# GLA output RMS norm: per-token scale computed on a partition-broadcast sum of squares instead of a statistics row and a diagonal matmul

A Trainium2 kernel in raw Bass, reviewed for correctness before it was run.

## The reference

~~~python
import jax, jax.numpy as jnp
from jax import lax
import numpy as np
D_MODEL = 2048
BATCH = 1
SEQ = 512
DEPTH = 1
ATTN_WIDTH = D_MODEL // 2
ATTN_HEAD_DIM = 128
ATTN_HEADS = ATTN_WIDTH // ATTN_HEAD_DIM
DILATED_PATTERNS = ((128, 1), (512, 4), (2048, 16))
ROPE_THETA = 500000.0
ROPE_DIM = ATTN_HEAD_DIM // 4
GLA_VALUE_WIDTH = D_MODEL - ATTN_WIDTH
GLA_KEY_WIDTH = GLA_VALUE_WIDTH // 2
GLA_HEADS = 4
GLA_DK = GLA_KEY_WIDTH // GLA_HEADS
GLA_DV = GLA_VALUE_WIDTH // GLA_HEADS
GLA_GATE_RANK = 16
GLA_GATE_NORMALIZER = 16.0
GLA_CHUNK = 64
IN_SPLITS = (ATTN_WIDTH, ATTN_WIDTH, ATTN_WIDTH,
             GLA_KEY_WIDTH, GLA_KEY_WIDTH, GLA_VALUE_WIDTH, GLA_VALUE_WIDTH,
             GLA_GATE_RANK, GLA_GATE_RANK)
IN_WIDTH = sum(IN_SPLITS)
D_FF = 5632
CONV_WIDTH = 3
EPS = 1e-6
kernel_name = "hymba_gla_dilated_attn_convglu_encoder"
def rmsnorm(x, g):
    xf = x.astype(jnp.float32)
    y = xf * lax.rsqrt(jnp.mean(xf * xf, axis=-1, keepdims=True) + EPS)
    return (y * g.astype(jnp.float32)).astype(x.dtype)
def apply_partial_rope(t):
    S = t.shape[1]
    pos = jnp.arange(S, dtype=jnp.float32)
    inv_freq = ROPE_THETA ** (-jnp.arange(0, ROPE_DIM, 2, dtype=jnp.float32) / ROPE_DIM)
    ang = pos[:, None] * inv_freq[None, :]
    cos = jnp.cos(ang)[None, :, None, :]
    sin = jnp.sin(ang)[None, :, None, :]
    tr = t[..., :ROPE_DIM].astype(jnp.float32)
    x1, x2 = tr[..., :ROPE_DIM // 2], tr[..., ROPE_DIM // 2:]
    rot = jnp.concatenate([x1 * cos - x2 * sin, x2 * cos + x1 * sin], axis=-1)
    return jnp.concatenate([rot.astype(t.dtype), t[..., ROPE_DIM:]], axis=-1)
def to_residues(t, d):
    B, S = t.shape[:2]
    rest = t.shape[2:]
    t = t.reshape((B, S // d, d) + rest)
    return jnp.swapaxes(t, 1, 2).reshape((B * d, S // d) + rest)
def from_residues(t, d, B):
    N, L = t.shape[:2]
    rest = t.shape[2:]
    t = t.reshape((B, d, L) + rest)
    return jnp.swapaxes(t, 1, 2).reshape((B, L * d) + rest)
def banded_attention(q, k, v, n_side):
    N, L, H, Dh = q.shape
    blk = n_side
    nb = -(-L // blk)
    Lp = nb * blk
    pad = Lp - L
    qb = jnp.pad(q, ((0, 0), (0, pad), (0, 0), (0, 0))).reshape(N, nb, blk, H, Dh)
    kp = jnp.pad(k, ((0, 0), (blk, pad + blk), (0, 0), (0, 0)))
    vp = jnp.pad(v, ((0, 0), (blk, pad + blk), (0, 0), (0, 0)))
    def key_blocks(t):
        return jnp.concatenate(
            [t[:, i * blk:i * blk + Lp].reshape(N, nb, blk, H, Dh) for i in range(3)], axis=2)
    kb, vb = key_blocks(kp), key_blocks(vp)
    s = jnp.einsum('nbqhd,nbkhd->nbhqk', qb, kb).astype(jnp.float32) * (Dh ** -0.5)
    qpos = jnp.arange(nb)[:, None] * blk + jnp.arange(blk)[None, :]
    kpos = jnp.arange(nb)[:, None] * blk - blk + jnp.arange(3 * blk)[None, :]
    qp_, kp_ = qpos[:, :, None], kpos[:, None, :]
    mask = (jnp.abs(kp_ - qp_) <= n_side) & (kp_ >= 0) & ((kp_ < L) | (kp_ == qp_))
    s = jnp.where(mask[None, :, None], s, -jnp.inf)
    m = jnp.max(s, axis=-1, keepdims=True)
    p = jnp.exp(s - m)
    den = jnp.sum(p, axis=-1, keepdims=True)
    lse = (m + jnp.log(den))[..., 0]
    p = p / den
    o = jnp.einsum('nbhqk,nbkhd->nbqhd', p.astype(vb.dtype), vb).reshape(N, Lp, H, Dh)[:, :L]
    lse = jnp.swapaxes(lse, 2, 3).reshape(N, Lp, H)[:, :L]
    return o, lse
def dilated_attention(q, k, v):
    B = q.shape[0]
    outs, lses = [], []
    for window, d in DILATED_PATTERNS:
        n_side = (window // 2) // d
        o, lse = banded_attention(to_residues(q, d), to_residues(k, d), to_residues(v, d), n_side)
        outs.append(from_residues(o, d, B).astype(jnp.float32))
        lses.append(from_residues(lse, d, B))
    w = jax.nn.softmax(jnp.stack(lses), axis=0)
    o = jnp.einsum('pbsh,pbshd->bshd', w, jnp.stack(outs))
    return o.astype(q.dtype)
def gla_chunked(q, k, v, g):
    B, S, H, K = q.shape
    V = v.shape[-1]
    C = GLA_CHUNK
    n = S // C
    q, k, v, g = (t.reshape(B, n, C, H, t.shape[-1]) for t in (q, k, v, g))
    b = jnp.cumsum(g, axis=2)
    b_ref = b[:, :, C // 2 - 1:C // 2]
    b_last = b[:, :, -1]
    a = jnp.einsum('bnihk,bnjhk->bnhij', q * jnp.exp(b - b_ref), k * jnp.exp(b_ref - b))
    a = jnp.where(jnp.tril(jnp.ones((C, C), dtype=bool)), a, 0.0)
    o_intra = jnp.einsum('bnhij,bnjhv->bnihv', a, v)
    q_in = q * jnp.exp(b)
    k_st = k * jnp.exp(b_last[:, :, None] - b)
    dec = jnp.exp(b_last)
    def step(state, xs):
        qc, kc, vc, dc = xs
        o = jnp.einsum('bihk,bhkv->bihv', qc, state)
        state = dc[..., None] * state + jnp.einsum('bjhk,bjhv->bhkv', kc, vc)
        return state, o
    xs = tuple(jnp.moveaxis(t, 1, 0) for t in (q_in, k_st, v, dec))
    _, o_inter = lax.scan(step, jnp.zeros((B, H, K, V), jnp.float32), xs)
    o = o_intra + jnp.moveaxis(o_inter, 0, 1)
    return o.reshape(B, S, H, V)
def hybrid_mixer(h, w_in, gf_up, gf_b, gb_up, gb_b, gla_norm_g, attn_norm_g, w_out):
    B, S, _ = h.shape
    f32 = jnp.float32
    proj = h @ w_in
    split_at = np.cumsum(IN_SPLITS)[:-1].tolist()
    aq, ak, av, gq, gk, gv, gr, zf, zb = jnp.split(proj, split_at, axis=-1)
    def heads(t, nh):
        return t.reshape(B, S, nh, -1)
    aq = apply_partial_rope(heads(aq, ATTN_HEADS))
    ak = apply_partial_rope(heads(ak, ATTN_HEADS))
    ao = dilated_attention(aq, ak, heads(av, ATTN_HEADS)).reshape(B, S, ATTN_WIDTH)
    ao = rmsnorm(ao, attn_norm_g)
    q = heads(gq, GLA_HEADS).astype(f32) * (GLA_DK ** -0.5)
    k = heads(gk, GLA_HEADS).astype(f32)
    v = heads(gv, GLA_HEADS).astype(f32)
    log_gf = jax.nn.log_sigmoid((zf @ gf_up + gf_b).astype(f32)) / GLA_GATE_NORMALIZER
    log_gb = jax.nn.log_sigmoid((zb @ gb_up + gb_b).astype(f32)) / GLA_GATE_NORMALIZER
    flip = lambda t: jnp.flip(t, axis=1)
    o_f = gla_chunked(q, k, v, heads(log_gf, GLA_HEADS))
    o_b = flip(gla_chunked(flip(q), flip(k), flip(v), flip(heads(log_gb, GLA_HEADS))))
    go = rmsnorm(o_f + o_b, gla_norm_g).astype(h.dtype)
    go = (go * jax.nn.silu(heads(gr, GLA_HEADS))).reshape(B, S, GLA_VALUE_WIDTH)
    return jnp.concatenate([ao, go], axis=-1) @ w_out
def conv_glu_ffn(h, w_gate, w_up, conv_w, conv_b, w_down):
    gate = h @ w_gate
    gate = lax.conv_general_dilated(
        gate, conv_w[:, None, :].astype(gate.dtype), window_strides=(1,),
        padding=((CONV_WIDTH // 2, CONV_WIDTH // 2),),
        dimension_numbers=('NWC', 'WIO', 'NWC'), feature_group_count=D_FF) + conv_b
    return (jax.nn.silu(gate) * (h @ w_up)) @ w_down
def setup_inputs(seed: int = 0) -> dict:
    key = jax.random.key(seed)
    ks = jax.random.split(key, 20)
    nrm = lambda k, shape, scale: jax.random.normal(k, shape, jnp.float32) * scale
    gain = lambda k, shape: 1.0 + 0.02 * jax.random.normal(k, shape, jnp.float32)
    L = DEPTH
    return {
        "x": jax.random.normal(ks[0], (BATCH, SEQ, D_MODEL), jnp.float32),
        "norm1_g": gain(ks[1], (L, D_MODEL)),
        "w_in": nrm(ks[2], (L, D_MODEL, IN_WIDTH), D_MODEL ** -0.5),
        "gf_up": nrm(ks[3], (L, GLA_GATE_RANK, GLA_KEY_WIDTH), GLA_GATE_RANK ** -0.5),
        "gf_b": nrm(ks[4], (L, GLA_KEY_WIDTH), 0.1),
        "gb_up": nrm(ks[5], (L, GLA_GATE_RANK, GLA_KEY_WIDTH), GLA_GATE_RANK ** -0.5),
        "gb_b": nrm(ks[6], (L, GLA_KEY_WIDTH), 0.1),
        "gla_norm_g": gain(ks[7], (L, GLA_DV)),
        "attn_norm_g": gain(ks[8], (L, ATTN_WIDTH)),
        "w_out": nrm(ks[9], (L, D_MODEL, D_MODEL), D_MODEL ** -0.5),
        "norm2_g": gain(ks[10], (L, D_MODEL)),
        "w_gate": nrm(ks[11], (L, D_MODEL, D_FF), D_MODEL ** -0.5),
        "w_up": nrm(ks[12], (L, D_MODEL, D_FF), D_MODEL ** -0.5),
        "conv_w": nrm(ks[13], (L, CONV_WIDTH, D_FF), CONV_WIDTH ** -0.5),
        "conv_b": nrm(ks[14], (L, D_FF), 0.02),
        "w_down": nrm(ks[15], (L, D_FF, D_MODEL), D_FF ** -0.5),
        "final_norm_g": gain(ks[16], (D_MODEL,)),
    }
def reference(x, norm1_g, w_in, gf_up, gf_b, gb_up, gb_b, gla_norm_g, attn_norm_g, w_out,
              norm2_g, w_gate, w_up, conv_w, conv_b, w_down, final_norm_g):
    h = x
    for l in range(DEPTH):
        h = h + hybrid_mixer(rmsnorm(h, norm1_g[l]), w_in[l], gf_up[l], gf_b[l], gb_up[l], gb_b[l],
                             gla_norm_g[l], attn_norm_g[l], w_out[l])
        h = h + conv_glu_ffn(rmsnorm(h, norm2_g[l]), w_gate[l], w_up[l], conv_w[l], conv_b[l], w_down[l])
    return rmsnorm(h, final_norm_g)
_drawn_inputs = setup_inputs
def setup_inputs(seed=0):
    import zlib
    import numpy as np
    out = dict(_drawn_inputs(seed))
    spreads = {}
    factors = {'gf_b': 5.427,
     'gb_b': 5.282,
     'gla_norm_g': 7.73,
     'attn_norm_g': 5.004,
     'norm2_g': 4.596,
     'conv_b': 6.678,
     'final_norm_g': 2.912}
    for name, (base, spread) in spreads.items():
        noise = np.random.default_rng([zlib.crc32(name.encode()), seed]).standard_normal(out[name].shape)
        drawn = base * np.exp(spread * noise) if base else spread * noise
        out[name] = __import__('jax').numpy.asarray(drawn.astype(out[name].dtype))
    for name, factor in factors.items():
        out[name] = (out[name] * factor).astype(out[name].dtype)
    return out
~~~

## The kernel before

This version passed the check below.

Parts that the change does not touch are left out, as marked.

~~~python
from contextlib import ExitStack
import concourse.bass as bass
import numpy as np
from concourse import mybir
F32 = mybir.dt.float32
F32R = mybir.dt.float32r
I32 = mybir.dt.int32
ALU = mybir.AluOpType
ACT = mybir.ActivationFunctionType
AX_X = mybir.AxisListType.X
P = 128
S = 512
D = 2048
ST = S // P
KT = D // P
EPS = 1e-6
AW = 1024
AH = 8
HD = AW // AH
ROPE = HD // 4
PATTERNS = ((128, 1), (512, 4), (2048, 16))
THETA = 500000.0
ASCALE = float(HD) ** -0.5
GH = 4
GK = 512
GV = 1024
DK = GK // GH
DV = GV // GH
RANK = 16
CH = 64
NC = S // CH
GSCALE = float(DK) ** -0.5
F = 5632
FT = F // P
G = 4
NG = FT // G
OFF_AQ, OFF_AK, OFF_AV = 0, AW, 2 * AW
OFF_GQ = 3 * AW
OFF_GK, OFF_GV = OFF_GQ + GK, OFF_GQ + 2 * GK
OFF_GR = OFF_GV + GV
OFF_Z = OFF_GR + GV
IN_W = OFF_Z + 2 * RANK
BLK = 512
KS = 2
SLAB = KS * BLK
NSL = KT // KS
IN_BLOCKS = [("gq", OFF_GQ, "f"), ("gk", OFF_GK, "f"), ("gv0", OFF_GV, "t"), ("gr0", OFF_GR, "f"),
# ... lines 48 to 50 left out
Z_SLABS = 2
Z_COL = IN_W - P
Z_KS = KT // Z_SLABS
IN0 = Z_SLABS
WG0 = IN0 + NSL * len(IN_BLOCKS)
HALF = NSL // 2
WA0 = WG0 + HALF * (D // BLK)
FF0 = WA0 + HALF * (D // BLK)
GROUP = 2 * NSL + 2 * (D // BLK)
RING = 3
START = {name: IN0 + NSL * b for b, (name, _, _) in enumerate(IN_BLOCKS)}
BANKS = {name: 1 + 4 * b for b, (name, _, _) in enumerate(IN_BLOCKS)}
def side_pieces():
    side = {}
    def put(n, piece, arg):
        side.setdefault(n, []).append((piece, arg))
    first = START["gv1"] - 11
    for hd in range(2 * GH):
        n = first + 4 * hd
        for k, piece in enumerate(("gate", "decay", "keys", "states_a", "states_b", "gla_out")):
            put(n + k, piece, hd)
        put(n, "gate_log", hd)
        if hd % 2:
            put(n + 6, "gla_norm", hd // 2)
            put(n + 7, "gla_scale", hd // 2)
    for b in range(2):
        for i, name in enumerate((f"aq{b}", f"ak{b}")):
            for m in range(4):
                put(START[name] + NSL + m, "rotate", (b, i, m))
    for h in range(AH):
        n = START["aq1"] - 3 + 6 * h if h < 4 else WG0 - 3 + 4 * (h - 4)
        for k, piece in enumerate(("scores", "pnorm", "ptrans", "pv")):
            put(n + k, piece, h)
    for i in range(HALF):
        put(START["av1"] + i + 1, "gla_cat", i)
    for i in range(2):
        put(WG0, "attn_cat", i)
    put(WA0 - 2, "attn_sum", 0)
    rank = {p: r for r, p in enumerate(("gla_scale", "gla_norm", "attn_cat", "gla_out", "gate", "states_a", "states_b", "gate_log",
                                         "keys", "decay", "pv"))}
    return {n: sorted(v, key=lambda x: rank.get(x[0], 99)) for n, v in side.items()}
SIDE = side_pieces()
NROWS = 2 * KT + AH + 2
G_N1, G_N2, G_AN, G_GN = 0, KT, 2 * KT, 2 * KT + AH
PCOLS = NROWS + 4 * FT
TAP = [NROWS + k * FT for k in range(3)]
CBIAS = NROWS + 3 * FT
TOEP = 2 * S - P
SCORE_ORDER = (1, 2, 3, 0)
def constant_tables():
    t = np.arange(P)
    same = (t[:, None] // CH) == (t[None, :] // CH)
    sums, masks = [], []
    for back in (False, True):
# ... lines 105 to 125 left out
def encoder_block(nc, x, norm1_g, w_in, gf_up, gf_b, gb_up, gb_b, gla_norm_g, attn_norm_g, w_out,
# ... lines 127 to 136 left out
    with ctx:
        def sem(name):
            return ctx.enter_context(nc.semaphore(name))
# ... lines 140 to 155 left out
        KB = 1024
# ... lines 157 to 182 left out
        offs = ar("offs", 80, [P, TOEP])
        sq = [ar(f"sq{i}", 84 + 4 * i, [P, S]) for i in range(2)]
        sqsum = ar("sqsum", 86, [P, S])
        hid = [ar("hid0", 56, [P, ST, BLK]), ar("hid1", 0, [P, ST, BLK]),
               ar("hid2", 32, [P, ST, BLK]), ar("hid3", 40, [P, ST, BLK])]
        act_hi = ar("act_hi", 16, [P, G, S], F32R)
        act_lo = ar("act_lo", 24, [P, G, S], F32R)
        cv = ar("cv", 64, [P, G, S])
        hn = [ar(f"hn{i}", at_kb, [P, ST, P]) for i, at_kb in enumerate((72, 74, 86, 88))]
        sqj = ar("sqj", 76, [P, BLK])
        gfin = ar("gfin", 78, [P, D])
        psum = [ctx.enter_context(nc.psum_tensor(name, [P, 4 * BLK], F32)) for name in ("dense", "side")]
        acc = [t[:, b * BLK:(b + 1) * BLK] for t in psum for b in range(4)]
        A, B = acc[:4], acc[4:]
        decays = psum[1][:, :].rearrange("p (t k c) -> p k t c", t=ST, k=4)
        SSQ, RSTD, SS2, MX, NMX, DEN, RDEN, DEC, ARSTD, ORSTD = 0, 4, 8, 24, 28, 32, 36, 40, 48, 52
        tab_in = sem("tab_in")
        offs_in = sem("offs_in")
        x_in = [sem(f"x_in{s}") for s in range(ST)]
        w_in_sem = [sem(f"w_landed{i}") for i in range(RING)]
        hi_done = sem("hi_done")
        lo_done = sem("lo_done")
        slab_done = sem("slab_done")
        bank_done = sem("bank_done")
        down_done = sem("down_done")
        hid_added = sem("hid_added")
        act_chain = sem("act_chain")
        dve_chain = sem("dve_chain")
        pool_init = sem("pool_init")
        pool_chain = sem("pool_chain")
        par_t = sem("par_t")
# ... lines 214 to 224 left out
        ghi_done = sem("ghi_done")
        g_done = sem("g_done")
        sums_done = sem("sums_done")
        decay_done = sem("decay_done")
        exp_done = sem("exp_done")
        keys_done = sem("keys_done")
        kst_t = sem("kst_t")
        kst_done = sem("kst_done")
        at_done = sem("at_done")
        at_masked = sem("at_masked")
        kv_done = sem("kv_done")
        kv_used = sem("kv_used")
        o_done = sem("o_done")
        o_saved = sem("o_saved")
        osq_done = sem("osq_done")
        osum_done = sem("osum_done")
        oinv_done = sem("oinv_done")
        orstd_done = sem("orstd_done")
        diag_done = sem("diag_done")
        obc_done = sem("obc_done")
        go_done = sem("go_done")
        in_act = sem("in_act")
        rope_done = sem("rope_done")
        score_done = sem("score_done")
        max_done = sem("max_done")
        p_exp = sem("p_exp")
        p_done = sem("p_done")
        p_turned = sem("p_turned")
        pt_act = sem("pt_act")
        pt_dve = sem("pt_dve")
        pv_done = sem("pv_done")
        sq_done = sem("sq_done")
        asum_done = sem("asum_done")
        ainv_done = sem("ainv_done")
        arstd_done = sem("arstd_done")
# ... lines 260 to 294 left out
        ORDER = [("gate", i) for i in range(NSL)] + [("down", i) for i in range(2 * (D // BLK))] \
            + [("up", i) for i in range(NSL)]
        FIRST = [w for w in ORDER if w[0] != "down"]
        LAST = [("down", k) for k in (0, 2, 1, 3, 4, 5, 6, 7)]
        PASSES = 2
        PT = ST // PASSES
# ... lines 301 to 330 left out
        def _(sp):
            def load(n0, src, g=0, step=0):
# ... lines 333 to 336 left out
                sp.dma_start(ksplit(raw[slot][:, :], c), src).then_inc(w_in_sem[slot], 16)
            sp.dma_start(ident, tables[:, 0:P]).then_inc(gain_in, 16)
            for src, r in ((norm1_g, G_N1), (norm2_g, G_N2), (attn_norm_g, G_AN), (gla_norm_g, G_GN)):
                k = src.shape[1] // P
# ... lines 341 to 360 left out
        def _(pool):
# ... lines 362 to 377 left out
            for i in range(2):
                pool.memset(at_m[i][:, :, :], 0.0).then_inc(pool_init, 1)
                pool.wait_ge(pool_init, 6 + i)
            pool.wait_ge(go_done, GH)
            pool.dma_start(offs[:, :], toep).then_inc(offs_in, 16)
            for h in range(AH):
# ... lines 384 to 386 left out
                else:
                    pool.wait_ge(sqsum_done, h)
                    pool.tensor_tensor(sqsum[:, :], sqsum[:, :], sq[h % 2][:, :], ALU.add).then_inc(sqsum_done, 1)
                if h == 3:
                    pool.wait_ge(x_ready, KT + 2 * GH)
                    for j in range(4):
                        pool.dma_start(hid[j][:, :, :], x_t[:, :, j * BLK:(j + 1) * BLK]).then_inc(hid_in[j], 16)
# ... lines 394 to 396 left out
            for p in range(PASSES):
                for j in range(3):
                    for m in range(PT):
                        pool.wait_ge(fsq_done, PT * (4 * p + j) + m + 1)
                        h = hid[j][:, PT * p + m, :]
                        pool.tensor_tensor(h, h, gfin[:, j * BLK:(j + 1) * BLK], ALU.mult).then_inc(gf_done, 1)
                        pool.wait_ge(gf_done, PT * (3 * p + j) + m + 1)
        n_tab = 16 * (3 + 4 + 4)
        IN_BANKS = 1 + 4 * len(IN_BLOCKS)
        OUT_BANKS = 4 * 2 * (D // BLK)
        DOWN_BANKS = 4 * (D // BLK)
        LAST_ADDED = OUT_BANKS + DOWN_BANKS * (NG - 1)
        @block.tensor
        def _(pe):
            def three(o, wh, wl, ah, al, first, last, weights_first):
# ... lines 412 to 414 left out
                return mm
            def slab(n0, wait, kind, banks, k0, first, last, free=None, inputs=(xT_hi, xT_lo)):
                slot = n0 % RING
                pe.wait_ge(lo_done, wait + 1)
# ... lines 419 to 439 left out
            def turn_tile(k, src, seq):
                if seq >= 4:
                    pe.wait_ge(x_ready, seq - 3)
                for s in range(ST):
                    mm = pe.transpose(B[k % 4][:, s * P:(s + 1) * P], src(s), ident)
                mm.then_inc(turned, 1)
            pe.wait_ge(xn_done, ST)
            pe.wait_ge(par_done, 1)
            def turn_x(k):
                turn_tile(k, lambda s: xin[s][:, k * P:(k + 1) * P], k)
            for k in range(4):
                turn_x(k)
            def gate(hd):
                h, d = divmod(hd, 2)
                if hd == 0:
                    pe.wait_ge(sums_done, 1)
                    pe.wait_ge(in_act, 1)
                    pe.wait_ge(par_done, 2)
                if hd >= 3:
                    pe.wait_ge(go_done, (hd - 1) // 2)
                w = small[64:P, d * GK + h * DK:d * GK + (h + 1) * DK]
                for t in range(ST):
                    mm = pe.matmul(B[0][:, t * P:(t + 1) * P], zrope[64:P, t * P:(t + 1) * P], w, start=True, stop=True)
                mm.then_inc(gate_pre, 1)
            def decay(hd):
                d = hd % 2
                pe.wait_ge(g_done, hd + 1)
                if hd:
                    pe.wait_ge(kv_used, 2 * hd)
                for t in (2, 3, 0, 1):
                    if hd and t < 2:
                        pe.wait_ge(o_saved, 2 * (hd - 1) + t + 1)
                    c = slice(t * P, (t + 1) * P)
                    pe.matmul(B[t][:, 0:3 * P], g_hi[:, c], sums[d], start=True, stop=False)
                    mm = pe.matmul(B[t][:, 0:3 * P], g_lo[:, c], sums[d], start=False, stop=True)
                mm.then_inc(decay_done, 1)
# ... lines 476 to 484 left out
            def states(hd, part):
                h, d = divmod(hd, 2)
                if part == 0:
                    pe.wait_ge(kst_done, hd + 1)
                    pe.wait_ge(in_act, BANKS[f"gv{h // 2}"] + 4)
                    if d == 0 and h:
                        pe.wait_ge(oinv_done, h)
                else:
                    pe.wait_ge(kv_used, 2 * hd + 1)
# ... lines 494 to 500 left out
                mm.then_inc(kv_done, 1)
            def gla_out(hd):
                h, d = divmod(hd, 2)
                pe.wait_ge(at_masked, hd + 1)
                pe.wait_ge(kv_used, 2 * hd + 2)
                if hd + 1 < 2 * GH:
                    pe.wait_ge(g_done, hd + 2)
                for v in range(2):
                    for t in range(ST):
                        c = slice(t * P, (t + 1) * P)
                        pe.matmul(B[v][:, c], gv[:, t, h * DV + v * P:h * DV + (v + 1) * P],
                                  at_m[d][:, t, :], start=(t == 0), stop=False, skip_group_check=True)
                    for c in range(NC - 1):
                        c = c if d else c + 1
                        mm = pe.matmul(B[v][:, c * CH:(c + 1) * CH], state[:, c, v * P:(v + 1) * P],
                                       e[2][:, c * CH:(c + 1) * CH], start=False, stop=True, skip_group_check=True)
                    mm.then_inc(o_done, 1)
            def gla_norm(h):
                pe.wait_ge(osq_done, h + 1)
                nxt = 2 * h + 2
                if nxt < 2 * GH:
                    pe.wait_ge(exp_done, nxt + 1)
                for v in range(2):
                    for t in range(ST):
                        mm = pe.matmul(B[3][:, t:t + 1], osq[:, v, t * P:(t + 1) * P], ones[:, 0:1],
                                       start=(v == 0 and t == 0), stop=(v == 1), skip_group_check=True)
                mm.then_inc(osum_done, 1)
            def gla_scale(h):
                pe.wait_ge(diag_done, h + 1)
                if h + 1 < GH:
                    pe.wait_ge(kst_done, 2 * h + 3)
                pe.matmul(B[0][:, :], ones[:, :], osq[:, 0, :], start=True, stop=True).then_inc(obc_done, 1)
            def scores(h):
                b, hh = divmod(h, 4)
                pe.wait_ge(rope_done, 8 * b + 4 + hh + 1)
                if h == 0:
                    pe.wait_ge(go_done, GH)
                else:
                    pe.wait_ge(pt_act, 2 * h)
                    pe.wait_ge(pt_dve, 2 * h)
                for t in SCORE_ORDER:
                    if h and t == 0:
                        pe.wait_ge(sq_done, h)
                        if h > 4:
                            pe.wait_ge(x_ready, KT + 2 * GH + h)
                    pe.matmul(B[t][:, :], qT[b][:, hh, t * P:(t + 1) * P], kT[b][:, hh, :], start=True, stop=True)\
                        .then_inc(score_done, 1)
            def ptrans(h):
# ... lines 549 to 555 left out
                pe.wait_ge(pt_act, 2 * h + 2)
                pe.wait_ge(pt_dve, 2 * h + 2)
                if hh == 0:
                    pe.wait_ge(in_act, BANKS[f"av{b}"] + 4)
                for j in range(ST):
                    mm = pe.matmul(B[0][:, :], vv[b][:, j, hh * HD:(hh + 1) * HD], probT[:, j, :],
                                   start=(j == 0), stop=(j == ST - 1))
                mm.then_inc(pv_done, 1)
            def attn_sum(_):
                pe.wait_ge(sqsum_done, AH)
                pe.wait_ge(pt_dve, 2 * AH)
                for t in range(ST):
                    mm = pe.matmul(B[1][:, t:t + 1], sqsum[:, t * P:(t + 1) * P], ones[:, 0:1], start=True, stop=True)
                mm.then_inc(asum_done, 1)
            pieces = {"gate": gate, "decay": decay, "keys": keys, "gla_out": gla_out, "gla_norm": gla_norm,
                      "gla_scale": gla_scale,
                      "states_a": lambda hd: states(hd, 0), "states_b": lambda hd: states(hd, 1),
                      "scores": scores, "ptrans": ptrans, "pv": pv, "attn_sum": attn_sum}
            for n in range(FF0):
                if n < IN0:
                    pe.wait_ge(lo_done, n + 1)
                    hi, lo = ksplit(w_hi[n][:, :], P), ksplit(w_lo[n][:, :], P)
                    for k in range(Z_KS):
                        kk = Z_KS * n + k
                        pe.wait_ge(x_ready, kk + 1)
                        if kk + 4 < KT:
                            turn_x(kk + 4)
                        mm = three(A[3][:, :], hi[:, k, :], lo[:, k, :], xT_hi[:, kk, :], xT_lo[:, kk, :],
                                   kk == 0, kk == KT - 1, True)
                    mm.then_inc(slab_done, 1)
                elif n < WG0:
# ... lines 587 to 681 left out
        def _(act):
            chain = [0]
            def link(ins):
                chain[0] += 1
                ins.then_inc(act_chain, 1)
                act.wait_ge(act_chain, chain[0])
            def split(n0, wait, g8):
# ... lines 689 to 693 left out
            act.wait_ge(par_t, 1)
            act.activation(par[:, 0:NROWS], B[0][:, 0:NROWS], ACT.Copy).then_inc(par_done, 1)
            for s in range(ST):
                act.wait_ge(x_in[s], 16)
# ... lines 698 to 715 left out
            def evac_in(n):
# ... lines 717 to 724 left out
                if name in ("av0", "aq1", "ak1", "av1"):
                    act.wait_ge(go_done, GH)
                for m in range(4):
                    if m == 3:
# ... lines 729 to 747 left out
                    act.activation(dst, src, fn, scale=scale).then_inc(in_act, 1)
            def gate(hd):
                act.wait_ge(gate_pre, hd + 1)
                if hd:
# ... lines 752 to 770 left out
                act.activation(stat[:, DEC:DEC + NC].rearrange("p (t c) -> p t c", t=ST), last, ACT.Exp)
                act.activation(tiles(e[3]), decays[:, 2], ACT.Exp).then_inc(exp_done, 1)
            def keys(hd):
                act.wait_ge(kst_t, hd + 1)
                act.activation(kst[:, :, :], B[0][:, :].rearrange("p (t k) -> p t k", k=P), ACT.Copy)\
                    .then_inc(kst_done, 1)
            def gla_out(hd):
                if hd % 2:
                    h = hd // 2
                    act.wait_ge(o_saved, 2 * (hd + 1))
                    for v in range(2):
                        ins = act.activation(osq[:, v, :], o_acc[:, v, :], ACT.Square)
                    ins.then_inc(osq_done, 1)
            def gla_norm(h):
                act.wait_ge(oinv_done, h + 1)
                act.activation(stat[:, ORSTD:ORSTD + ST], stat[:, ORSTD:ORSTD + ST], ACT.Sqrt).then_inc(orstd_done, 1)
            def scores(h):
                act.wait_ge(max_done, h + 1)
                for t in range(ST):
                    ins = act.activation(prob[:, t, :], prob[:, t, :], ACT.Exp, bias=stat[:, NMX + t:NMX + t + 1],
                                         accum_out=stat[:, DEN + t:DEN + t + 1])
                ins.then_inc(p_exp, 1)
            def ptrans(h):
                for j in (0, 2):
                    act.wait_ge(p_turned, 4 * h + j + 1)
                    act.activation(probT[:, j, :], B[j][:, :], ACT.Copy).then_inc(pt_act, 1)
            def pv(h):
                act.wait_ge(pv_done, h + 1)
                if h < 4:
                    act.activation(qT[0][:, h, :], B[0][:, :], ACT.Copy)
                else:
# ... lines 802 to 806 left out
            def gla_cat(i):
                act.wait_ge(slab_done, START["av1"] + i + 1)
                for c in (2 * i, 2 * i + 1):
                    act.activation(xT_hi[:, c, :], go[:, c, :], ACT.Copy).then_inc(xhi_done, 1)
            def attn_cat(i):
                act.wait_ge(slab_done, WG0)
                for h in (2 * i, 2 * i + 1):
                    act.activation(xT_hi[:, AH + h, :], qT[0][:, h, :], ACT.Copy, scale=par[:, G_AN + h:G_AN + h + 1])\
                        .then_inc(xhi_done, 1)
            def attn_sum(_):
                act.wait_ge(ainv_done, 1)
                act.activation(stat[:, ARSTD:ARSTD + ST], stat[:, ARSTD:ARSTD + ST], ACT.Sqrt).then_inc(arstd_done, 1)
            pieces = {"gate": gate, "decay": decay, "keys": keys, "gla_out": gla_out, "gla_norm": gla_norm,
                      "scores": scores, "ptrans": ptrans, "pv": pv, "gla_cat": gla_cat, "attn_cat": attn_cat,
                      "attn_sum": attn_sum}
            for n in range(FF0):
                if n:
                    split(n + 2, n + 2, 0)
                if n == IN0 + 2:
                    act.wait_ge(par_t, 2)
                    act.activation(par[:, NROWS:], B[0][:, NROWS:PCOLS], ACT.Copy).then_inc(par_done, 1)
                evac_in(n)
                for piece, arg in SIDE.get(n, ()):
                    if piece in pieces:
                        pieces[piece](arg)
                if n >= WA0 and (n - WA0) % HALF == HALF - 1:
                    j = (n - WA0) // HALF
                    for s in range(ST):
                        act.wait_ge(hid_added, OUT_BANKS // 2 + 4 * j + s + 1)
                        act.activation(sqj[:, :], hid[j][:, s, :], ACT.Square,
                                       accum_out=stat[:, SS2 + 4 * s + j:SS2 + 4 * s + j + 1]).then_inc(ssq_done, 1)
                        act.wait_ge(ssq_done, ST + 4 * j + s + 1)
            act.wait_ge(inv_done, ST + 1)
            act.activation(stat[:, RSTD:RSTD + ST], stat[:, RSTD:RSTD + ST], ACT.Sqrt).then_inc(rstd_done, 1)
            for k in range(4):
                tile_hi(k, G_N2, KT + k)
# ... lines 843 to 876 left out
            def final_squares(q):
                p, j = divmod(q, 4)
                for m in range(PT):
                    s = PT * p + m
                    act.wait_ge(hid_added, LAST_ADDED + PT * q + m + 1)
                    act.activation(sqj[:, :], hid[j][:, s, :], ACT.Square,
                                   accum_out=stat[:, SS2 + 4 * s + j:SS2 + 4 * s + j + 1]).then_inc(fsq_done, 1)
                    act.wait_ge(fsq_done, PT * q + m + 1)
            def final_scale(p):
                r = stat[:, RSTD + PT * p:RSTD + PT * (p + 1)]
                act.wait_ge(inv_done, ST + 1 + p + 1)
                act.activation(r, r, ACT.Sqrt).then_inc(rstd_done, 1)
                act.wait_ge(rstd_done, ST + 1 + p + 1)
                for j in range(2):
                    for m in range(PT):
                        s = PT * p + m
                        act.wait_ge(gf_done, PT * (3 * p + j) + m + 1)
                        act.activation(hid[j][:, s, :], hid[j][:, s, :], ACT.Copy,
                                       scale=stat[:, RSTD + s:RSTD + s + 1]).then_inc(fin_act, 1)
            for i, (_, k) in enumerate(LAST):
                if i + 2 < len(LAST):
# ... lines 898 to 906 left out
        def _(dve):
            chain = [0]
            def link(ins):
                chain[0] += 1
                ins.then_inc(dve_chain, 1)
                dve.wait_ge(dve_chain, chain[0])
            def split(n0, wait):
                slot = n0 % RING
                dve.wait_ge(hi_done, wait + 1)
                dve.tensor_tensor(w_lo[slot][:, :], raw[slot][:, :], w_hi[slot][:, :].bitcast(F32), ALU.subtract)\
                    .then_inc(lo_done, 1)
            def inverse(src, dst, width, waited):
                link(dve.tensor_scalar(dst, src, 1.0 / width, EPS, ALU.mult, ALU.add))
                dve.reciprocal(dst, dst).then_inc(waited, 1)
# ... lines 921 to 941 left out
            def rotate(arg):
# ... lines 943 to 950 left out
                link(dve.tensor_tensor(src, src, small[0:ROPE, 0:S], ALU.mult))
                dve.tensor_tensor(src, src, zrope[0:ROPE, :], ALU.add).then_inc(rope_done, 1)
            rotated = []
            def gate_log(hd):
                dve.wait_ge(l_done, hd + 1)
                dve.scalar_tensor_tensor(out=gt[:, :], in0=B[0][:, :], scalar=0.0,
# ... lines 957 to 960 left out
            def decay(hd):
# ... lines 962 to 964 left out
                for i, src in enumerate((gq, gk, gq, gk)):
                    ins = dve.tensor_tensor(e[i][:, :], e[i][:, :], src[:, h, :], ALU.mult)
                ins.then_inc(keys_done, 1)
            def keys(hd):
                d = hd % 2
# ... lines 970 to 973 left out
                for t in range(ST):
                    ins = dve.copy_predicated(at_m[d][:, t, :], mask, B[1][:, t * P:(t + 1) * P])
                ins.then_inc(at_masked, 1)
            def states(hd, part):
                d = hd % 2
                dve.wait_ge(kv_done, 2 * hd + part + 1)
                for i in range(4):
# ... lines 981 to 986 left out
                    elif step < NC - 1:
                        ins = dve.scalar_tensor_tensor(out=state[:, nxt, :], in0=state[:, c, :],
                                                       scalar=stat[:, DEC + c:DEC + c + 1], in1=kv,
                                                       op0=ALU.mult, op1=ALU.add)
                        if i == 3 or step == NC - 2:
                            ins.then_inc(kv_used, 1)
                            dve.wait_ge(kv_used, 2 * hd + part + 1)
                        else:
                            link(ins)
            def gla_out(hd):
                d = hd % 2
                for v in range(2):
                    dve.wait_ge(o_done, 2 * hd + v + 1)
                    if d == 0:
                        ins = dve.tensor_copy(o_acc[:, v, :], B[v][:, :])
                    else:
                        ins = dve.tensor_tensor(o_acc[:, v, :], o_acc[:, v, :], B[v][:, :], ALU.add)
                    ins.then_inc(o_saved, 1)
            def gla_norm(h):
                dve.wait_ge(osum_done, h + 1)
                inverse(B[3][:, 0:ST], stat[:, ORSTD:ORSTD + ST], DV, oinv_done)
                dve.wait_ge(orstd_done, h + 1)
                for t in range(ST):
                    ins = dve.tensor_scalar(osq[:, 0, t * P:(t + 1) * P], ident, stat[:, ORSTD + t:ORSTD + t + 1], None,
                                            ALU.mult)
                ins.then_inc(diag_done, 1)
            def gla_scale(h):
                dve.wait_ge(obc_done, h + 1)
                for v in range(2):
                    ins = dve.scalar_tensor_tensor(out=o_acc[:, v, :], in0=o_acc[:, v, :],
                                                   scalar=par[:, G_GN + v:G_GN + v + 1], in1=B[0][:, :],
                                                   op0=ALU.mult, op1=ALU.mult)
                link(ins)
                for v in range(2):
                    ins = dve.tensor_tensor(go[:, 2 * h + v, :], go[:, 2 * h + v, :], o_acc[:, v, :], ALU.mult)
                ins.then_inc(go_done, 1)
            def scores(h):
                if h == 0:
                    dve.wait_ge(offs_in, 16)
                for i, t in enumerate(SCORE_ORDER):
                    dve.wait_ge(score_done, 4 * h + i + 1)
                    x0 = S - P - t * P
                    ins = dve.tensor_tensor_reduce(out=prob[:, t, :], in0=B[t][:, :], in1=offs[:, x0:x0 + S],
                                                   scale=ASCALE, scalar=-3e38, op0=ALU.add, op1=ALU.max,
                                                   accum_out=stat[:, MX + t:MX + t + 1])
                link(ins)
                dve.tensor_scalar(stat[:, NMX:NMX + ST], stat[:, MX:MX + ST], -1.0, None, ALU.mult)\
                    .then_inc(max_done, 1)
            def pnorm(h):
                dve.wait_ge(p_exp, h + 1)
                link(dve.reciprocal(stat[:, RDEN:RDEN + ST], stat[:, DEN:DEN + ST]))
                for t in range(ST):
                    ins = dve.tensor_scalar(prob[:, t, :], prob[:, t, :], stat[:, RDEN + t:RDEN + t + 1], None, ALU.mult)
                ins.then_inc(p_done, 1)
            def ptrans(h):
                for j in (1, 3):
# ... lines 1043 to 1049 left out
            def pv(h):
                if h >= 4:
                    dve.wait_ge(xhi_done, KT + AH + h + 1)
                    dve.wait_ge(sq_done, h + 1)
                    dve.scalar_tensor_tensor(out=xT_lo[:, AH + h, :], in0=B[0][:, :],
                                             scalar=par[:, G_AN + h:G_AN + h + 1],
                                             in1=xT_hi[:, AH + h, :].bitcast(F32), op0=ALU.mult, op1=ALU.subtract)\
                        .then_inc(x_ready, 1)
            def attn_cat(i):
                for h in (2 * i, 2 * i + 1):
                    dve.wait_ge(xhi_done, KT + AH + h + 1)
                    dve.scalar_tensor_tensor(out=xT_lo[:, AH + h, :], in0=qT[0][:, h, :],
                                             scalar=par[:, G_AN + h:G_AN + h + 1],
                                             in1=xT_hi[:, AH + h, :].bitcast(F32), op0=ALU.mult, op1=ALU.subtract)\
                        .then_inc(x_ready, 1)
            def attn_sum(_):
                dve.wait_ge(asum_done, 1)
                inverse(B[1][:, 0:ST], stat[:, ARSTD:ARSTD + ST], AW, ainv_done)
            pieces = {"gate_log": gate_log, "decay": decay, "keys": keys, "gla_out": gla_out, "gla_norm": gla_norm,
                      "gla_scale": gla_scale,
                      "states_a": lambda hd: states(hd, 0), "states_b": lambda hd: states(hd, 1),
                      "scores": scores, "pnorm": pnorm, "ptrans": ptrans, "pv": pv, "gla_cat": gla_cat,
                      "attn_cat": attn_cat, "attn_sum": attn_sum, "rotate": rotate}
            for n in range(FF0):
                if n:
                    split(n + 2, n + 2)
                b, i = divmod(n - WG0, HALF)
                if n >= WG0 and i == HALF - 1:
                    j = b % 4
                    if b < 4:
                        dve.wait_ge(hid_in[j], 16)
                    for s in range(ST):
                        if s == 3:
                            dve.wait_ge(slab_done, n + 1)
                        else:
                            dve.wait_ge(bank_done, 3 * (len(IN_BLOCKS) + b) + s + 1)
                        h = hid[j][:, s, :]
                        if b < 4:
                            dve.tensor_tensor(h, h, A[s][:, :], ALU.add).then_inc(hid_added, 1)
                        else:
                            dve.wait_ge(arstd_done, 1)
                            dve.wait_ge(hid_added, 4 * (b - 4) + s + 1)
                            dve.scalar_tensor_tensor(out=h, in0=A[s][:, :], scalar=stat[:, ARSTD + s:ARSTD + s + 1],
                                                     in1=h, op0=ALU.mult, op1=ALU.add).then_inc(hid_added, 1)
                for piece, arg in SIDE.get(n, ()):
                    if piece in pieces:
# ... lines 1096 to 1104 left out
            def scale_tile(k):
# ... lines 1106 to 1108 left out
                for s in range(ST):
                    ins = dve.tensor_scalar(hn[k % 4][:, s, :], hid[j][:, s, c * P:(c + 1) * P],
                                            stat[:, RSTD + s:RSTD + s + 1], None, ALU.mult)
                ins.then_inc(hn_done, 1)
            def turned_lo(k):
                dve.wait_ge(xhi_done, 2 * KT + k + 1)
# ... lines 1115 to 1124 left out
            def ffn(order, n0, g, step):
                for i, (what, k) in enumerate(order):
# ... lines 1127 to 1136 left out
                    if what == "gate" and k == NSL - 1:
                        dve.wait_ge(gpar_done, g + 1)
                        for m in range(4):
                            dve.wait_ge(conv1, G * g + m + 1)
                            dve.scalar_tensor_tensor(out=cv[:, m, 1:S], in0=A[m][:, 0:S - 1],
                                                     scalar=gpar[:, 0, m:m + 1], in1=cv[:, m, 1:S],
                                                     op0=ALU.mult, op1=ALU.add).then_inc(conv_first, 1)
                            dve.wait_ge(conv_first, G * g + m + 1)
                            dve.scalar_tensor_tensor(out=cv[:, m, 0:S - 1], in0=A[m][:, 1:S],
                                                     scalar=gpar[:, 2, m:m + 1], in1=cv[:, m, 0:S - 1],
                                                     op0=ALU.mult, op1=ALU.add).then_inc(conv2, 1)
                    if what == "up" and k == NSL - 1:
                        for m in range(5):
                            if m < 4:
# ... lines 1151 to 1153 left out
                                else:
                                    dve.wait_ge(bank_done, bank_base(what, 0, g, step) + m + 1)
                                dve.tensor_tensor(cv[:, m, :], cv[:, m, :], B[m][:, :], ALU.mult).then_inc(act_done, 1)
                            if m:
                                dve.wait_ge(ahi_done, G * g + m)
                                dve.tensor_tensor(act_lo[:, m - 1, :], cv[:, m - 1, :],
                                                  act_hi[:, m - 1, :].bitcast(F32), ALU.subtract).then_inc(alo_done, 1)
                    if what == "down" and k % 2:
                        j = k // 2
                        banks = B if j % 2 == 0 else A
                        for s in range(ST):
# ... lines 1165 to 1168 left out
                            h = hid[j][:, s, :]
                            dve.tensor_tensor(h, h, banks[s][:, :], ALU.add).then_inc(hid_added, 1)
            ffn(FIRST, FF0, 0, 0)
            with dve.Fori(1, NG) as g:
# ... lines 1173 to 1178 left out
            def last_add(q):
                p, j = divmod(q, 4)
                for m in range(PT):
                    dve.wait_ge(down_done, PT * q + m + 1)
                    h = hid[j][:, PT * p + m, :]
                    dve.tensor_tensor(h, h, acc[PT * j + m][:, :], ALU.add).then_inc(hid_added, 1)
            def final_scale(p):
                dve.wait_ge(fsq_done, 4 * PT * (p + 1))
# ... lines 1187 to 1190 left out
                for j in (2, 3):
                    for m in range(PT):
                        s = PT * p + m
                        h, r = hid[j][:, s, :], stat[:, RSTD + s:RSTD + s + 1]
                        if j == 2:
                            dve.wait_ge(gf_done, PT * (3 * p + j) + m + 1)
                            dve.tensor_scalar(h, h, r, None, ALU.mult).then_inc(fin_done, 1)
                        else:
                            dve.scalar_tensor_tensor(out=h, in0=h, scalar=r, in1=gfin[:, 3 * BLK:4 * BLK],
                                                     op0=ALU.mult, op1=ALU.mult).then_inc(fin_done, 1)
            for i, (_, k) in enumerate(LAST):
                if i + 2 < len(LAST):
# ... lines 1203 to 1210 left out
_NAMES = ["x", "norm1_g", "w_in", "gf_up", "gf_b", "gb_up", "gb_b", "gla_norm_g", "attn_norm_g", "w_out",
          "norm2_g", "w_gate", "w_up", "conv_w", "conv_b", "w_down", "final_norm_g"]
def kernel(**inputs):
# ... lines 1214 to 1219 left out
    aps = [nc.dram_tensor(k, a.shape, mybir.dt.from_np(a.dtype), kind="ExternalInput").ap() for k, a in arrays.items()]
    out = nc.dram_tensor("out", inputs["x"].shape, F32, kind="ExternalOutput").ap()
# ... lines 1222 to 1225 left out
~~~

## The change

The change shortens the RMS norm at the end of each GLA head. VectorE first adds the two halves of the squared output, then one matmul with an all-ones matrix puts every token's sum of squares on all 128 partitions at once. The inverse and the square root then run in place on that broadcast tile, and `gla_scale` multiplies by it directly. This drops the diagonal build, the second matmul into `B[0]` and the waits and semaphores that protected it.

~~~diff
--- before.py
+++ after.py
@@ -70,8 +70,9 @@
         for k, piece in enumerate(("gate", "decay", "keys", "states_a", "states_b", "gla_out")):
             put(n + k, piece, hd)
         put(n, "gate_log", hd)
         if hd % 2:
+            put(n + 6, "gla_squares", hd // 2)
             put(n + 6, "gla_norm", hd // 2)
             put(n + 7, "gla_scale", hd // 2)
     for b in range(2):
         for i, name in enumerate((f"aq{b}", f"ak{b}")):
@@ -85,9 +86,9 @@
         put(START["av1"] + i + 1, "gla_cat", i)
     for i in range(2):
         put(WG0, "attn_cat", i)
     put(WA0 - 2, "attn_sum", 0)
-    rank = {p: r for r, p in enumerate(("gla_scale", "gla_norm", "attn_cat", "gla_out", "gate", "states_a", "states_b", "gate_log",
+    rank = {p: r for r, p in enumerate(("gla_scale", "gla_squares", "gla_norm", "attn_cat", "gla_out", "gate", "states_a", "states_b", "gate_log",
                                          "keys", "decay", "pv"))}
     return {n: sorted(v, key=lambda x: rank.get(x[0], 99)) for n, v in side.items()}
 SIDE = side_pieces()
 NROWS = 2 * KT + AH + 2
@@ -194,9 +195,9 @@
         psum = [ctx.enter_context(nc.psum_tensor(name, [P, 4 * BLK], F32)) for name in ("dense", "side")]
         acc = [t[:, b * BLK:(b + 1) * BLK] for t in psum for b in range(4)]
         A, B = acc[:4], acc[4:]
         decays = psum[1][:, :].rearrange("p (t k c) -> p k t c", t=ST, k=4)
-        SSQ, RSTD, SS2, MX, NMX, DEN, RDEN, DEC, ARSTD, ORSTD = 0, 4, 8, 24, 28, 32, 36, 40, 48, 52
+        SSQ, RSTD, SS2, MX, NMX, DEN, RDEN, DEC, ARSTD = 0, 4, 8, 24, 28, 32, 36, 40, 48
         tab_in = sem("tab_in")
         offs_in = sem("offs_in")
         x_in = [sem(f"x_in{s}") for s in range(ST)]
         w_in_sem = [sem(f"w_landed{i}") for i in range(RING)]
@@ -236,13 +237,12 @@
         kv_used = sem("kv_used")
         o_done = sem("o_done")
         o_saved = sem("o_saved")
         osq_done = sem("osq_done")
+        osq_added = sem("osq_added")
         osum_done = sem("osum_done")
         oinv_done = sem("oinv_done")
         orstd_done = sem("orstd_done")
-        diag_done = sem("diag_done")
-        obc_done = sem("obc_done")
         go_done = sem("go_done")
         in_act = sem("in_act")
         rope_done = sem("rope_done")
         score_done = sem("score_done")
@@ -454,10 +454,8 @@
                 if hd == 0:
                     pe.wait_ge(sums_done, 1)
                     pe.wait_ge(in_act, 1)
                     pe.wait_ge(par_done, 2)
-                if hd >= 3:
-                    pe.wait_ge(go_done, (hd - 1) // 2)
                 w = small[64:P, d * GK + h * DK:d * GK + (h + 1) * DK]
                 for t in range(ST):
                     mm = pe.matmul(B[0][:, t * P:(t + 1) * P], zrope[64:P, t * P:(t + 1) * P], w, start=True, stop=True)
                 mm.then_inc(gate_pre, 1)
@@ -515,22 +513,13 @@
                         mm = pe.matmul(B[v][:, c * CH:(c + 1) * CH], state[:, c, v * P:(v + 1) * P],
                                        e[2][:, c * CH:(c + 1) * CH], start=False, stop=True, skip_group_check=True)
                     mm.then_inc(o_done, 1)
             def gla_norm(h):
-                pe.wait_ge(osq_done, h + 1)
+                pe.wait_ge(osq_added, h + 1)
                 nxt = 2 * h + 2
                 if nxt < 2 * GH:
                     pe.wait_ge(exp_done, nxt + 1)
-                for v in range(2):
-                    for t in range(ST):
-                        mm = pe.matmul(B[3][:, t:t + 1], osq[:, v, t * P:(t + 1) * P], ones[:, 0:1],
-                                       start=(v == 0 and t == 0), stop=(v == 1), skip_group_check=True)
-                mm.then_inc(osum_done, 1)
-            def gla_scale(h):
-                pe.wait_ge(diag_done, h + 1)
-                if h + 1 < GH:
-                    pe.wait_ge(kst_done, 2 * h + 3)
-                pe.matmul(B[0][:, :], ones[:, :], osq[:, 0, :], start=True, stop=True).then_inc(obc_done, 1)
+                pe.matmul(B[3][:, :], ones[:, :], osq[:, 0, :], start=True, stop=True).then_inc(osum_done, 1)
             def scores(h):
                 b, hh = divmod(h, 4)
                 pe.wait_ge(rope_done, 8 * b + 4 + hh + 1)
                 if h == 0:
@@ -567,9 +556,8 @@
                 for t in range(ST):
                     mm = pe.matmul(B[1][:, t:t + 1], sqsum[:, t * P:(t + 1) * P], ones[:, 0:1], start=True, stop=True)
                 mm.then_inc(asum_done, 1)
             pieces = {"gate": gate, "decay": decay, "keys": keys, "gla_out": gla_out, "gla_norm": gla_norm,
-                      "gla_scale": gla_scale,
                       "states_a": lambda hd: states(hd, 0), "states_b": lambda hd: states(hd, 1),
                       "scores": scores, "ptrans": ptrans, "pv": pv, "attn_sum": attn_sum}
             for n in range(FF0):
                 if n < IN0:
@@ -782,9 +770,9 @@
                         ins = act.activation(osq[:, v, :], o_acc[:, v, :], ACT.Square)
                     ins.then_inc(osq_done, 1)
             def gla_norm(h):
                 act.wait_ge(oinv_done, h + 1)
-                act.activation(stat[:, ORSTD:ORSTD + ST], stat[:, ORSTD:ORSTD + ST], ACT.Sqrt).then_inc(orstd_done, 1)
+                act.activation(osq[:, 1, :], osq[:, 1, :], ACT.Sqrt).then_inc(orstd_done, 1)
             def scores(h):
                 act.wait_ge(max_done, h + 1)
                 for t in range(ST):
                     ins = act.activation(prob[:, t, :], prob[:, t, :], ACT.Exp, bias=stat[:, NMX + t:NMX + t + 1],
@@ -1001,21 +989,19 @@
                         ins = dve.tensor_copy(o_acc[:, v, :], B[v][:, :])
                     else:
                         ins = dve.tensor_tensor(o_acc[:, v, :], o_acc[:, v, :], B[v][:, :], ALU.add)
                     ins.then_inc(o_saved, 1)
+            def gla_squares(h):
+                dve.wait_ge(osq_done, h + 1)
+                dve.tensor_tensor(osq[:, 0, :], osq[:, 0, :], osq[:, 1, :], ALU.add).then_inc(osq_added, 1)
             def gla_norm(h):
                 dve.wait_ge(osum_done, h + 1)
-                inverse(B[3][:, 0:ST], stat[:, ORSTD:ORSTD + ST], DV, oinv_done)
+                inverse(B[3][:, :], osq[:, 1, :], DV, oinv_done)
+            def gla_scale(h):
                 dve.wait_ge(orstd_done, h + 1)
-                for t in range(ST):
-                    ins = dve.tensor_scalar(osq[:, 0, t * P:(t + 1) * P], ident, stat[:, ORSTD + t:ORSTD + t + 1], None,
-                                            ALU.mult)
-                ins.then_inc(diag_done, 1)
-            def gla_scale(h):
-                dve.wait_ge(obc_done, h + 1)
                 for v in range(2):
                     ins = dve.scalar_tensor_tensor(out=o_acc[:, v, :], in0=o_acc[:, v, :],
-                                                   scalar=par[:, G_GN + v:G_GN + v + 1], in1=B[0][:, :],
+                                                   scalar=par[:, G_GN + v:G_GN + v + 1], in1=osq[:, 1, :],
                                                    op0=ALU.mult, op1=ALU.mult)
                 link(ins)
                 for v in range(2):
                     ins = dve.tensor_tensor(go[:, 2 * h + v, :], go[:, 2 * h + v, :], o_acc[:, v, :], ALU.mult)
@@ -1065,9 +1051,9 @@
             def attn_sum(_):
                 dve.wait_ge(asum_done, 1)
                 inverse(B[1][:, 0:ST], stat[:, ARSTD:ARSTD + ST], AW, ainv_done)
             pieces = {"gate_log": gate_log, "decay": decay, "keys": keys, "gla_out": gla_out, "gla_norm": gla_norm,
-                      "gla_scale": gla_scale,
+                      "gla_squares": gla_squares, "gla_scale": gla_scale,
                       "states_a": lambda hd: states(hd, 0), "states_b": lambda hd: states(hd, 1),
                       "scores": scores, "pnorm": pnorm, "ptrans": ptrans, "pv": pv, "gla_cat": gla_cat,
                       "attn_cat": attn_cat, "attn_sum": attn_sum, "rotate": rotate}
             for n in range(FF0):
~~~

## The check

The check is the build for the chip, then a run in the instruction-level simulator with its race detector on. The run must end, and the outputs must be finite and agree with the reference within bounds. The ways it can end:

A. it passes
B. a data race: two accesses to the same memory (SBUF, PSUM or DRAM) that nothing orders, a PSUM bank conflict among them
C. a semaphore race: a wait that different increments can meet, or an increment or clear that is not ordered with a wait and can change what the wait sees
D. deadlock or hang: instructions wait on each other for ever, whether the build finds the cycle, the simulator stops, or the run times out
E. NaN or inf turns up in an output or on the way
F. wrong values: finite, but they differ from the reference by more than the check allows
G. a read of memory that was never written or still holds another tile's data, or an access out of bounds
H. the build refuses the kernel: no space, an operand or instruction that the hardware rules do not allow, or a check of the builder such as low-precision accumulation
I. the chip stops the program with an error

## The review, before the run

Take odd `hd = 2h+1` with base step n. The pieces fall as follows:
- n+5: `gla_out(hd)`, `decay(hd+1)`
- n+6: `gla_squares(h)`, `gla_norm(h)`, `keys(hd+1)`
- n+7: `gla_scale(h)`, `states_a(hd+1)`
- n+8: `gate(hd+2)`

The new rank tuple puts `gla_squares` before `gla_norm` on VectorE. PE and ACT skip it through their `pieces` filter.

**osq[:, 0].** ACT squares it (`osq_done`). VectorE waits for that, adds in place and raises `osq_added`. PE waits `osq_added, h + 1`, reads it and raises `osum_done`. The next ACT write is the squares of `hd+2`, behind `o_saved` increments that follow VectorE's `osum_done` wait. Ordered.

**osq[:, 1].** It now lives until `gla_scale`.
- `inverse` writes it only after `osum_done`, so after the add has read it.
- `link` separates the `tensor_scalar` from the reciprocal.
- ACT takes its square root after `oinv_done`, and `gla_scale` reads it after `orstd_done`.
- The reads finish at `link(ins)`, before any later `o_saved`, so the next Square cannot overtake them.

**Bank B[3].** The matmul now fills the whole bank instead of four columns.
- Earlier kv contents: `gla_out` already waited `kv_used, 2 * hd + 2`.
- Decay contents of `hd+1`: `exp_done, nxt + 1`.
- Next writer, `states_a(hd+1)`: it has d = 0 and head h+1, so it waits `oinv_done, h + 1`. That comes after the PSUM read, which `link` closes.
- For h = 3 there is no next head, and `scores(0)` waits `go_done, GH`.

**Bank B[0].** `gate` drops its `go_done` wait, which guarded the broadcast that `gla_scale` used to read there. The last user before `gate(hd+2)` is the key transpose of `hd+1`. PE's `states_a` one step earlier waits `kst_done` for it. Gate results are covered by `g_done` in `decay` and `gla_out`. The old `kst_done` wait in PE's `gla_scale` has nothing left to protect.

**Counts.** `osq_added`, `osum_done`, `oinv_done`, `orstd_done` and `go_done` each rise once per head, and each wait on them in `gla_norm` and `gla_scale` is h+1. No wait shown in the code names `diag_done`, `obc_done` or `ORSTD` any longer.

**Deadlock.** PE at n+6 now needs VectorE's step n+6 up to the add. VectorE first does `split(n+8)`, which needs ACT's split and the slot of slab n+5. PE finished that slab before reaching this piece. PE's `keys` does not wait on the square root. No cycle.

**Least trusted place.** `gla_scale` reads `go`, which appears to hold the activated `gr` block written by ACT. The old `obc_done` wait followed PE's slab of step n+7, so it might have carried an `in_act` ordering too.
- For h = 0 the scale sits at `START["gv1"]`, and `gla_norm` one step earlier.
- If `gv1` follows `gr0`, that earlier step holds the last `gr0` slab.
- ACT calls `evac_in(n)` before its pieces, so an evacuation at the last slab precedes the square root, and `orstd_done` covers it.
- The body of `evac_in` is left out. The w_out drain, under `i == HALF - 1` with `slab_done, n + 1`, drains at the last slab. Three `bank_done` increments per input block fit the same scheme.
- If `gv1` follows `gr0` and evacuation were one step later, this would be a race.

Arena addresses of `osq` are also hidden. However, half 0 was already live into `gla_scale`, and half 1 now matches it.

**Numerics and legality.** `ones.T @ osq` sums all 128 channels per token. Adding the halves first gives 256 = `DV`. The gain is per channel and the scale per token, as before. The same `ones` and `osq[:, 0, :]` operands already formed a legal 512-column matmul. That is one bank, within the limit in the Trainium skill's "PSUM — Partial Sum Buffer". The VectorE op takes one PSUM input.

Chances: A 0.87, B 0.05, C 0.01, D 0.02, E 0.01, F 0.02, G 0.01, H 0.01, I 0.00.

Forecast: A

## The result

The version passed the check.

## Which parts matter

Each of these was run through the same check:

- the change without its part at lines 243 to 459 (from `diag_done = sem("diag_done")`) of the kernel before: passed the check

## Why

The run decides the main point: the whole change passed. The places below carry the risk.

**Order of the two VectorE pieces at n+6.** VectorE's `gla_norm` waits `osum_done`. That comes from the PE matmul, which waits `pe.wait_ge(osq_added, h + 1)`, and `osq_added` is raised by VectorE's `gla_squares`. So the add must come first in VectorE's program. The new rank tuple puts `"gla_squares"` ahead of `"gla_norm"`. A name missing from that tuple gets `rank.get(x[0], 99)` and sorts after `gla_norm`. VectorE would then stand at the earlier `osum_done` wait while the add PE needs sat behind it, which is a deadlock (not run).

**Sum before broadcast.** The matmul reads only `osq[:, 0, :]`, so it is right only after the add. `osq_added` orders that. Keeping the old `osq_done` wait would have let PE read half 0 while VectorE was updating it (not run).

**osq half 1.** It first holds the second set of squares and then the inverse.
- `inverse(B[3][:, :], osq[:, 1, :], DV, oinv_done)` writes it after `osum_done`, hence after the add read it.
- ACT's Sqrt follows `oinv_done`, and `gla_scale` follows `orstd_done`.
- The next Square waits `o_saved`. VectorE raises that only after `link(ins)` in `gla_scale` has confirmed that the reads are done.

**Bank B[3].** The result grew from four columns to the whole bank.
- The decay results of the next pass are protected by the unchanged `pe.wait_ge(exp_done, nxt + 1)`.
- The next head's `states` waits `pe.wait_ge(oinv_done, h)`. Counting for head h+1, that is the (h+1)-th increment, which this head's reciprocal raises.
- The reciprocal comes after `link` on the `tensor_scalar` that read the bank.
- Head 3 has no successor; `scores(0)` waits `go_done, GH`.

**Bank B[0] and the dropped gate wait.** The wait `pe.wait_ge(go_done, (hd - 1) // 2)` kept `gate` from overwriting the broadcast that `gla_scale` read from `B[0]`. The scale now lies in SBUF, so that read is gone. What remains in `B[0]` before `gate(hd)`:
- The key transposes of `hd-1` are covered by `pe.wait_ge(kst_done, hd + 1)` in `states` part 0, one step earlier on PE.
- The `gla_out` result of `hd-2` is covered by the `o_saved` wait in `decay(hd-1)`.
- ACT's Exp reads of the decay results of `hd-1` come, in ACT's program, before the Copy that raises `kst_done`.

The partial run kept this wait and the two unused semaphores and also passed. So the wait was harmless with the new data path, and the full run passed without it. Had `gla_scale` still read `B[0]`, dropping it would have opened a race (not run).

**Numbers.** The ones matmul sums over 128 channels for each token, and the added halves make 256, which is `DV`. `inverse` scales by `1.0 / width` and adds `EPS` as before. Every partition receives the same token scale, and the per-partition gain still comes from `par`.

The evidence does not settle which of the kept waits are needed, since none was removed alone. It also does not show how `go` is first written, since the body of `evac_in` is left out; the pass says only that the detector found nothing there and that the outputs agreed. No timing is shown.

## On a chip

The reciprocal square root still rests on ACT's Sqrt, now taken over a full tile; the Trainium skill's page "ScalarE: Activation LUTs" gives Sqrt a loose error budget and asks for measurement, so accuracy on a chip stays open. Nothing shown measures time on a chip.

## The review in hindsight

The forecast was right. The deciding steps were the bank accounts: `B[3]` closed by `oinv_done, h + 1` after `link`, and `B[0]` closed by `kst_done` in PE's `states_a` "one step earlier". The full run agrees that the check passes without the dropped gate wait; the partial run, which kept it, shows only that it did no harm.

One omission is in the least trusted place. The review worried that the old `obc_done` wait "might have carried an `in_act` ordering too" for `go`. It did not note that the old VectorE `gla_norm` already waited `orstd_done, h + 1`, raised by the same ACT piece at the same step. ACT's program-order cover of `go` was therefore there before and is kept; only an ordering through PE could have been lost.

The deadlock paragraph could also have named the rank default of 99, by which leaving the new name out of the tuple would have caused one here. The review did record that the tuple places `gla_squares` before `gla_norm`.

## What to carry to other kernels

When a result moves from PSUM to SBUF, list every wait that protected the old bank and find, for each other tenant of that bank, the wait that still covers it; do this, and check what else the old guard ordered, before dropping it. When a result grows to fill a bank, recheck the previous and next tenants with real semaphore counts. When a new piece joins a sorted schedule, check that its place in each engine's order puts the increment ahead of any wait that depends on it.
